# A change to a kernel

A Trainium2 kernel in raw Bass. Each change is traced through the code before it is run; then its result is given, and at the end why.

## The inputs

From the reference program:

~~~python
D_MODEL = 1024
BATCH = 1
SEQ = 1024
DEPTH = 1
DEC_BATCH = 8
DEC_SEQ = 4
PAST_LEN = 1024
PAGE_SIZE = 128
NSA_HEADS = 8
NSA_GROUPS = 2
NSA_HPG = NSA_HEADS // NSA_GROUPS
HEAD_DIM = 64
CMP_STRIDE = 16
CMP_LEN = 2 * CMP_STRIDE
CMP_HID = HEAD_DIM
SLC_BLOCK = 64
N_SEL = 16
WINDOW = 512
Q_BLOCK = 128
GLA_HEADS = 4
GLA_DK = 64
GLA_DV = 128
GLA_GATE_RANK = 16
GLA_TAU = 16.0
GLA_CHUNK = 64
D_FF = -(-8 * D_MODEL // (3 * 256)) * 256
EPS = 1e-6
NSA_Q = NSA_HEADS * HEAD_DIM
NSA_KV = 2 * NSA_GROUPS * HEAD_DIM
NSA_GATE = 3 * NSA_HEADS
GLA_QK = GLA_HEADS * GLA_DK
GLA_V = GLA_HEADS * GLA_DV
SPLIT_SIZES = (NSA_Q, NSA_KV, NSA_KV, NSA_KV, NSA_GATE, GLA_QK, GLA_QK, GLA_V, GLA_GATE_RANK, GLA_V, 2 * D_MODEL)
SPLIT_POINTS = tuple(int(s) for s in np.cumsum(SPLIT_SIZES)[:-1])
D_IN = sum(SPLIT_SIZES)
kernel_name = 'hybrid_nsa_gla_adaln_decoder_step'
~~~

The reference program's inputs, by name, type and shape:

~~~text
x_prompt: float32 [1, 1024, 1024]
x_sample: float32 [8, 4, 1024]
cache_cmp_kv: float32 [1, 80, 128, 2, 2, 64]
cache_slc_kv: float32 [1, 80, 128, 2, 2, 64]
state_win_kv: float32 [1, 8, 512, 2, 2, 64]
state_gla: float32 [1, 8, 4, 64, 128]
page_table: int32 [8, 8]
c_prompt: float32 [1, 1024]
c_sample: float32 [8, 1024]
w_ada: float32 [1, 1024, 6144]
b_ada: float32 [1, 6144]
g_pre_mix: float32 [1, 1024]
g_post_mix: float32 [1, 1024]
w_in: float32 [1, 1024, 4904]
cmp_w1_k: float32 [1, 2048, 64]
cmp_b1_k: float32 [1, 64]
cmp_w2_k: float32 [1, 64, 64]
cmp_pe_k: float32 [1, 32, 64]
cmp_w1_v: float32 [1, 2048, 64]
cmp_b1_v: float32 [1, 64]
cmp_w2_v: float32 [1, 64, 64]
cmp_pe_v: float32 [1, 32, 64]
w_gla_a2: float32 [1, 16, 256]
b_gla_a: float32 [1, 256]
gla_norm_g: float32 [1, 128]
w_nsa_o: float32 [1, 512, 1024]
w_gla_o: float32 [1, 512, 1024]
w_out: float32 [1, 1024, 1024]
g_pre_ffn: float32 [1, 1024]
g_post_ffn: float32 [1, 1024]
w_ff_gate: float32 [1, 1024, 2816]
w_ff_up: float32 [1, 1024, 2816]
w_ff_down: float32 [1, 2816, 1024]
~~~

## The kernel

This version passes the check below. Parts that the changes do not touch are left out, as marked.

~~~python
from contextlib import ExitStack
import numpy as np
import concourse.bacc as bacc
import concourse.bass as bass
from concourse import mybir
from concourse.bass_utils import run_bass_kernel_spmd
F32 = mybir.dt.float32
I32 = mybir.dt.int32
ALU = mybir.AluOpType
ACT = mybir.ActivationFunctionType
X = mybir.AxisListType.X
P = 128
D = 1024
KD = D // P
SEQ = 1024
QT = SEQ // P
NB = 8
DS = 4
ST = NB * DS
T = SEQ + ST
TT = QT + 1
# ... lines 22 to 26 left out
WIN = 512
HD = 64
HP = 4
GD = 2 * HD
GDK = 64
GDV = 128
GH = 4
# ... lines 34 to 40 left out
CL = 32
CS = 16
# ... lines 43 to 57 left out
Z_Q, Z_KC, Z_KS, Z_KW, Z_QG, Z_KG, Z_VC, Z_VS, Z_VW, Z_VG, ZU = 0, 4, 5, 6, 7, 9, 11, 12, 13, 14, 18
Z_TAIL = Z_VS
SH1, SC1, GA1, SH2, SC2, GA2 = (8 * i for i in range(6))
V_BADA, V_GPRE, V_GPOST, V_GPRE2, V_GPOST2, V_GNORM, V_B1K, V_B1V, V_N = 0, 48, 56, 64, 72, 80, 81, 82, 83
# ... lines 62 to 76 left out
def allocate(nc, ctx):
# ... lines 78 to 81 left out
    def sem(name):
        return nc.alloc_semaphore(name)
    m.sb, m.sem = sb, sem
    m.ps = ctx.enter_context(nc.psum_tensor("ps", [P, 8, 512], F32))
# ... lines 86 to 106 left out
    m.peT = sb("peT", [P, 64])
    m.ident = sb("ident", [P, P])
# ... lines 109 to 114 left out
    m.w2 = sb("compress_w2", [P, 2, P])
    m.cbias = sb("compress_bias", [P, 2])
# ... lines 117 to 120 left out
    m.ckT = held[:, 0:(1 + NB) * 64].rearrange("p (b n) -> p b n", n=64)
    m.cvt = held[0:64, 576:576 + (1 + NB) * GD].rearrange("p (b n) -> p b n", n=GD)
    z = m.zT[:, :, :].rearrange("p a b -> p (a b)")
    m.tail = z[:, Z_TAIL * T:ZU * T]
    m.vgf = m.vg[:, :, :, :].rearrange("p i h v -> p (i h v)")
    m.midw = z[:, Z_QG * T:Z_VC * T]
# ... lines 127 to 137 left out
    m.hold = z[:, Z_QG * T:Z_QG * T + 1536]
    m.w_in = [sem(f"weights_in_slot{i}") for i in range(SLOTS)]
    m.w_used = sem("weight_units_used")
# ... lines 141 to 143 left out
def w_block(w, col, rows=D, n=P):
    return w.rearrange("(k p) n -> p k n", p=P)[:, :rows // P, col:col + n]
def dyn_block(w, unit):
    return w.rearrange("(k p) n -> p k n", p=P)[:, :, bass.ds(unit * P, P)]
def product(pe, out, w, rhs, first=True, last=True):
    nk = w.shape[1]
    for k in range(nk):
        ins = pe.matmul(out, w[:, k, :], rhs(k), start=first and k == 0, stop=last and k == nk - 1)
    return ins
def load_page(sp, m, I, cache, batch, j, out, done):
    page = sp.value_load(m.pt[0:1, bass.ds(batch * NPAGE + j, 1)], min_val=0, max_val=m.n_pool - 1)
    src = I[cache][0].rearrange("n t a g d -> n t (a g d)")[bass.ds(page, 1)]
    sp.dma_start(out, src.rearrange("o t c -> t (o c)")).then_inc(done, 16)
EARLY = 16
LATER = 48 - EARLY
def load_ada_unit(e, m, I, unit, slot, done):
    e.dma_start(m.ring[:, slot], dyn_block(I["w_ada"][0], unit)).then_inc(done, 16)
def ada_product(pe, m, pair, k0=0):
    for k in range(KD):
        q = 32 * (k % 4)
        ins = pe.matmul(m.ps[q:q + 32, 7, 0:2 * P], m.cT[:, k, :], m.ring[:, 2 * pair:2 * pair + 2, k, :],
# ... lines 165 to 168 left out
        ins = pe.matmul(m.ps[:, 7, 256 + c * NCOND:256 + (c + 1) * NCOND], m.ada_rows[:, c * P:(c + 1) * P], m.fold[:, :],
                        start=True, stop=True)
    return ins
def ada_keep(act, m, unit):
    return act.activation(m.modT[:, bass.ds(unit, 2), :],
                          m.ps[:, 7, 256:256 + 2 * NCOND].rearrange("p (u c) -> p u c", c=NCOND), ACT.Copy)
def ada_rows(act, m):
    return act.activation(m.ada_rows[:, :], m.ps[:, 7, 0:2 * P], ACT.Copy)
def modulation(m, dve, a, b, step):
    def col(v, n=8):
        return m.vecT[:, v:v + n].unsqueeze(2).to_broadcast([P, n, NCOND])
    dve.tensor_tensor(m.modT[:, a:b, :], m.modT[:, a:b, :], col(V_BADA + a, b - a), ALU.add).then_inc(step, 1)
    dve.wait_ge(step, 1)
    n = 1
    for sec, g, plus in ((SC1, V_GPRE, 1.0), (GA1, V_GPOST, 0.0), (SC2, V_GPRE2, 1.0), (GA2, V_GPOST2, 0.0)):
# ... lines 184 to 190 left out
def load_first_layer(sp, w, to, g, done):
    r = slice(64 * g, 64 * g + 64)
    sp.dma_start(to[r, :, r], w[0].rearrange("(t d) h -> d t h", d=HD)).then_inc(done, 16)
def gelu_act(act, sums, x, u, bias, r, cmp_mm, g_act, g_dve):
    act.wait_ge(cmp_mm, r + 1)
    act.activation(x, sums, ACT.Identity, bias=bias).then_inc(g_act, 1)
    act.wait_ge(g_dve, 4 * r + 3 if isinstance(r, int) else r * 4 + 3)
    act.activation(u, u, ACT.Tanh, scale=0.7978845608028654).then_inc(g_act, 1)
def gelu_dve(dve, x, u, h, r, g_act, g_dve):
    dve.wait_ge(g_act, r * 2 + 1)
    dve.tensor_tensor(u, x, x, ALU.mult).then_inc(g_dve, 1)
    dve.wait_ge(g_dve, r * 4 + 1)
    dve.tensor_scalar(u, u, 0.044715, 1.0, ALU.mult, ALU.add).then_inc(g_dve, 1)
    dve.wait_ge(g_dve, r * 4 + 2)
    dve.tensor_tensor(u, u, x, ALU.mult).then_inc(g_dve, 1)
    dve.wait_ge(g_act, r * 2 + 2)
    dve.scalar_tensor_tensor(out=h, in0=u, scalar=1.0, in1=x, op0=ALU.add, op1=ALU.mult).then_inc(g_dve, 1)
def stage_prepare(m, I, O):
    nc, ps = m.nc, m.ps
    xs = m.zT[:, 0:9, 0:D]
    rows = m.work[:, 0:P]
    pes = m.work[0:64, P:2 * P]
    cr = m.work[0:NCOND, 1024:2048]
    junk = m.work[:, 2400:2400 + D]
# ... lines 215 to 222 stand in the diff
    id0, rows_T, rows_out = m.sem("ident_ready"), m.sem("rows_transposed"), m.sem("row_columns_ready")
    mod_step, rows_ok, turned_last = m.sem("modulation_steps"), m.sem("modulation_rows"), m.sem("modulation_turned")
    sq_done, ms_done, sqrt_done, xn_done = (m.sem("squares_done"), m.sem("mean_square_steps"), m.sem("rstd_ready"),
                                            [m.sem("even_x_scaled"), m.sem("odd_x_scaled")])
# ... lines 227 to 233 stand in the diff
    g_act, g_dve, out_mm = m.sem("gelu_by_act"), m.sem("gelu_by_dve"), m.sem("compressed_products")
# ... lines 235 to 276 stand in the diff
            for s in range(2):
                sp.wait_ge(m.w_used, EARLY - 4 + s + 1)
                load_query_unit(sp, m, I, s, s)
        @block.gpsimd
        def _(pool):
            pool.memset(m.narrow[:, :, 56:64], 0.0)
            pool.memset(m.narrow[:, :, RANK:32], 0.0).then_inc(id0, 1)
            pool.wait_ge(id0, 1)
            pool.memset(m.ident[:, :], 0.0).then_inc(id0, 1)
            pool.wait_ge(id0, 2)
            pool.affine_select(out=m.ident[:, :], in_=m.ident[:, :], compare_op=ALU.not_equal, fill=1.0, base=0,
                               pattern=[[-1, P]], channel_multiplier=1).then_inc(id0, 1)
            pool.wait_ge(id0, 3)
            for i, w in enumerate((w1[0], m.w2[:, 0:1, :])):
                if i:
                    pool.wait_ge(w_set[0], 2)
# ... lines 293 to 310 stand in the diff
            pe.wait_ge(vec_in, 16 * 14)
            pe.transpose(ps[:, 6, 0:V_N], rows[0:V_N, :], m.ident[0:V_N, 0:V_N])
            pe.transpose(ps[:, 6, 128:192], pes, m.ident[0:64, 0:64])
            pe.wait_ge(c_in, 32)
            for k in range(KD):
                ins = pe.transpose(ps[:, 6, 256 + 16 * k:256 + 16 * k + NCOND], cr[:, k * P:(k + 1) * P],
# ... lines 317 to 370 stand in the diff
                if g >= 4:
                    pe.wait_ge(ev_act if g % 2 == 0 else ev_dve, (g - 4) // 2 + 1)
                for e in range(2):
                    pe.wait_ge(xn_done[e], 2 * half + 2)
                for i in range(4):
                    ins = pe.transpose(ps[:, g % 4, i * P:(i + 1) * P], xs[:, 4 * half + i, j * P:(j + 1) * P],
                                       m.ident[:, :])
                ins.then_inc(xT_done, 1)
            pe.wait_ge(xn_done[0], 5)
            for j in range(KD):
                ins = pe.transpose(ps[:, 4, j * ST:(j + 1) * ST], xs[0:ST, QT, j * P:(j + 1) * P],
                                   m.ident[0:ST, 0:ST])
# ... lines 383 to 388 stand in the diff
                    load_first_layer(act, I[wa], w1[kv], g, w_ok)
                    act.dma_start(m.w2[64 * g:64 * g + 64, kv, 64 * g:64 * g + 64], I[wb][0]).then_inc(w_ok, 16)
            def square(i, n):
# ... lines 392 to 426 stand in the diff
            act.activation(rstd, rec, ACT.Sqrt).then_inc(sqrt_done, 1)
            act.wait_ge(sqrt_done, 1)
            for i in range(0, TT, 2):
                n = P if i < QT else ST
                act.activation(xs[0:n, i, :], xs[0:n, i, :], ACT.Copy, scale=rstd[0:n, i:i + 1]).then_inc(xn_done[0], 1)
            act.wait_ge(mod_step, 2)
            for g, (j, half) in enumerate(groups):
                if g % 2 == 0:
                    act.wait_ge(xT_done, g + 1)
                    act.activation(m.hT[:, j, half * 512:(half + 1) * 512], ps[:, g % 4, :], ACT.Identity,
                                   bias=m.modT[:, SH1 + j, 0:1], scale=m.modT[:, SC1 + j, 0:1]).then_inc(ev_act, 1)
        @block.vector
        def _(dve):
            dve.memset(ss, 1.0).then_inc(ms_done, 1)
            dve.memset(one, 1.0).then_inc(pos_sum, 1)
            dve.memset(m.cT[:, :, NCOND:32], 0.0)
            for w in (w1[1], m.w2[:, 1:2, :]):
                for g in range(2):
                    dve.memset(w[64 * g:64 * g + 64, :, 64 - 64 * g:128 - 64 * g], 0.0).then_inc(w_set[1], 1)
            dve.wait_ge(rows_T, 1)
            dve.tensor_copy(m.vecT[:, :], ps[:, 6, 0:V_N]).then_inc(rows_out, 1)
            dve.tensor_copy(m.peT[:, :], ps[:, 6, 128:192]).then_inc(rows_out, 1)
            dve.tensor_reduce(m.fold[:, :], m.ident[:, :].rearrange("p (j c) -> p c j", j=4)[:, 0:NCOND, :], X, ALU.add)
# ... lines 450 to 493 stand in the diff
            dve.wait_ge(turned_last, 2)
            modulation(m, dve, 0, EARLY, mod_step)
            for g, (j, half) in enumerate(groups):
                if g % 2 == 1:
                    dve.wait_ge(xT_done, g + 1)
                    dve.tensor_scalar(m.hT[:, j, half * 512:(half + 1) * 512], ps[:, g % 4, :],
                                      m.modT[:, SC1 + j, 0:1], m.modT[:, SH1 + j, 0:1], ALU.mult, ALU.add).then_inc(
                                          ev_dve, 1)
            dve.wait_ge(xT_done, 17)
            hs = m.hT[:, :, SEQ:T].rearrange("p j (b s) -> p j b s", s=DS)
            pss = ps[:, 4, 0:KD * ST].rearrange("p (j b s) -> p j b s", b=NB, s=DS)
# ... lines 505 to 509 left out
def per_batch(m, sec):
    return m.modT[:, sec:sec + 8, 1:NCOND].unsqueeze(3).to_broadcast([P, 8, NB, DS])
def load_query_unit(sp, m, I, u, slot):
    for g in range(2):
        sp.dma_start(m.ring[:, slot, :, g * HD:(g + 1) * HD],
                     w_block(I["w_in"][0], C_Q + (4 * g + u) * HD, n=HD)).then_inc(m.w_in[slot], 16)
def stage_project(m, I, O):
    nc, ps = m.nc, m.ps
# ... lines 518 to 532 left out
    w_in = I["w_in"][0]
# ... lines 534 to 560 left out
    def stores(i):
        n = P if i < QT else ST
        def rows(name, half):
            if i < QT:
                a = O[name + "_p"][0, 0].rearrange("t a g d -> t (a g d)")
                first = i * P if name != "win" else i * P - (SEQ - WIN)
                return a[first:first + P, half * GD:(half + 1) * GD]
            a = O[name + "_s"][0].rearrange("b t a g d -> b t (a g d)")
            return a[:, WIN - DS:WIN, half * GD:(half + 1) * GD] if name == "win" else a[:, :, half * GD:(half + 1) * GD]
# ... lines 570 to 572 left out
        else:
            out = [(rows("cmp", 0), kst[0:n, i % NS, 0]), (rows("cmp", 1), kst[0:n, i % NS, 3])]
        out += [(rows("slc", 0), kst[0:n, i % NS, 1]), (rows("slc", 1), m.vtm[0:n, i, 0, :])]
# ... lines 576 to 579 left out
    with nc.Block() as block:
        @block.sync
        def _(sp):
            sp.dma_start(wa2[0:RANK, :], I["w_gla_a2"][0]).then_inc(a2_in, 16)
            sp.dma_start(wa2[RANK:RANK + 1, :], I["b_gla_a"]).then_inc(a2_in, 16)
            for u in range(1, PAIRS):
                if u >= 2:
                    sp.wait_ge(made, 7 * (u - 1))
                for x in range(2):
# ... lines 589 to 591 left out
                    else:
                        sp.dma_start(m.ring[:, slot], w_block(w_in, cols[2 * u + x - QU])).then_inc(m.w_in[slot], 16)
# ... lines 594 to 601 left out
        def _(pool):
# ... lines 603 to 617 left out
            for u in range(PAIRS):
                q = sets[u % 2]
                for slot in q.slots:
                    pool.wait_ge(m.w_in[slot], 16 * (l0[slot] + 2 + u // 2))
# ... lines 622 to 631 left out
        def _(pe):
# ... lines 633 to 676 left out
            for u in range(PAIRS):
                q = sets[u % 2]
                for slot in q.slots:
                    pe.wait_ge(m.w_in[slot], 16 * (l0[slot] + 2 + u // 2))
# ... lines 681 to 808 left out
    ins = pool.affine_select(out=ap, in_=ap, compare_op=ALU.is_ge, fill=0.0, base=base, pattern=pattern,
                             channel_multiplier=mult)
    return ins
def stage_gla(m, I, O):
    nc, ps = m.nc, m.ps
    tail = m.zT[:, Z_TAIL:ZU, :].rearrange("p a b -> p (a b)")
    ogf = m.oglaT[:, :, :].rearrange("p a b -> p (a b)")
    W = m.work
# ... lines 817 to 831 left out
    ss, ms, rec, rstd = (W[:, 64 * i:64 * i + TT * GH] for i in range(4))
# ... lines 833 to 848 left out
    with nc.Block() as block:
# ... lines 850 to 865 left out
        def _(pool):
# ... lines 867 to 880 left out
            first = [(m1.rearrange("p (c t) -> p c t", c=4), [[32, 4], [1, 32]], 0, -1),
# ... lines 882 to 903 left out
        def _(pe):
            for p in range(2):
# ... lines 906 to 927 left out
                def sums(i):
                    for hh in range(2):
                        for a in range(2):
                            pe.matmul(ps[:, 4 + 2 * (i % 2) + hh, 0:P], am[:, i % 2, (2 * hh + a) * P:(2 * hh + a + 1) * P],
                                      m.vg[:, i, 2 * p + hh, :], start=a == 0, stop=False)
                    for c in range(2):
                        for hh in range(2):
                            r = slice(64 * hh, 64 * hh + 64)
                            bank = 4 + 2 * (i % 2) + hh
                            ins = pe.matmul(ps[64 * c:64 * c + 64, bank, 0:P],
                                            q[r, i * P + 64 * c:i * P + 64 * c + 64], S[r, 2 * i + c, :], start=False, stop=True)
                    ins.then_inc(o_mm, 1)
# ... lines 940 to 984 left out
        def _(act):
            for p in range(2):
                half = lambda a, h: a[:, 0:SEQ].rearrange("p (c h t) -> p c h t", h=2, t=32)[:, :, h, :]
# ... lines 988 to 1009 left out
            for i in range(TT):
# ... lines 1011 to 1014 left out
                act.activation(sqb[i % 2][0:n], m.vg[0:n, i].rearrange("p h v -> p (h v)"), ACT.Square).then_inc(sq, 1)
# ... lines 1016 to 1018 left out
            for i in range(TT):
                n = P if i < QT else ST
                act.wait_ge(oT, i + 1)
                act.activation(m.oglaT[:, :, i * P:i * P + n], ps[:, i % 4, :].rearrange("p (h t) -> p h t", h=GH)[:, :, 0:n],
                               ACT.Copy, scale=m.vecT[:, V_GNORM:V_GNORM + 1]).then_inc(ow, 1)
        @block.vector
        def _(dve):
# ... lines 1026 to 1035 left out
            for p in range(2):
# ... lines 1037 to 1054 left out
                half = lambda a, h: a[:, 0:SEQ].rearrange("p (c h t) -> p c h t", h=2, t=32)[:, :, h, :]
# ... lines 1056 to 1061 left out
                dve.tensor_tensor(half(Ko, 0), half(E2[1], 0), half(k, 0), ALU.mult).then_inc(m_done, 1)
# ... lines 1063 to 1097 left out
                dve.tensor_tensor(amS.rearrange("p (h t) -> p h t", h=2),
                                  ps[0:ST, 1:3, 0:ST],
                                  mS.unsqueeze(1).to_broadcast([ST, 2, ST]), ALU.mult).then_inc(smp, 1)
# ... lines 1101 to 1109 left out
                dve.tensor_tensor(S0, S0, decay[:, 16:24].unsqueeze(2).to_broadcast([P, NB, GDV]), ALU.mult).then_inc(smp, 1)
# ... lines 1111 to 1115 left out
            for i in range(TT):
                n = P if i < QT else ST
                dve.wait_ge(sq, i + 1)
                dve.tensor_reduce(ss[0:n, i * GH:(i + 1) * GH], sqb[i % 2][0:n].rearrange("p (h v) -> p h v", h=GH),
                                  X, ALU.add).then_inc(nrm, 1)
            dve.wait_ge(nrm, TT)
            dve.tensor_scalar(ms, ss, 1.0 / GDV, EPS, ALU.mult, ALU.add).then_inc(nrm, 1)
# ... lines 1123 to 1130 left out
def stage_compress(m, I, O):
    nc, ps = m.nc, m.ps
    w1 = [first_layer_in_ring(m), m.tail[:, 0:4096].rearrange("p (t h) -> p t h", h=P)]
    kt = [m.work[:, 1024 * i:1024 * (i + 1)].rearrange("p (t n) -> p t n", t=CS) for i in range(2)]
    x, u, h = ([m.work[:, 2048 + 128 * i + 64 * kv:2048 + 128 * i + 64 * kv + 63] for kv in range(2)] for i in range(3))
    w_set, w_ok = m.sem("prompt_block_diagonal_zeroed"), m.sem("prompt_value_weights_in")
    kt_done, cmp_mm = m.sem("prompt_tokens_laid_out"), m.sem("prompt_compress_sums")
    g_act, g_dve, out_mm = m.sem("prompt_gelu_by_act"), m.sem("prompt_gelu_by_dve"), m.sem("prompt_compressed_products")
    with nc.Block() as block:
# ... lines 1140 to 1148 left out
        def _(pool):
            for g in range(2):
                pool.memset(w1[1][64 * g:64 * g + 64, :, 64 - 64 * g:128 - 64 * g], 0.0).then_inc(w_set, 1)
# ... lines 1152 to 1155 left out
        def _(pe):
            for kv in range(2):
                if kv:
                    pe.wait_ge(w_ok, 32)
                pe.wait_ge(kt_done, 2)
# ... lines 1161 to 1163 left out
                ins.then_inc(cmp_mm, 1)
            for kv in range(2):
                pe.wait_ge(g_dve, 4 * kv + 4)
# ... lines 1167 to 1170 left out
                ins.then_inc(out_mm, 1)
        @block.scalar
        def _(act):
            act.activation(kt[1].rearrange("p t n -> p n t"),
                           m.zT[:, Z_VC, 0:SEQ].rearrange("p (n t) -> p n t", t=CS), ACT.Copy).then_inc(kt_done, 1)
# ... lines 1176 to 1178 left out
        def _(dve):
            dve.wait_ge(kt_done, 1)
            dve.tensor_copy(kt[0].rearrange("p t n -> p n t"),
                            m.zT[:, Z_KC, 0:SEQ].rearrange("p (n t) -> p n t", t=CS)).then_inc(kt_done, 1)
            for kv in range(2):
                gelu_dve(dve, x[kv], u[kv], h[kv], kv, g_act, g_dve)
                dve.wait_ge(out_mm, kv + 1)
# ... lines 1186 to 1189 left out
def stage_samples(m, I, O):
    nc, ps = m.nc, m.ps
    W, tail = m.work, m.tail
    RB = 2 * HP * DS
    BQ = P // RB
    NQ = NB // BQ
    kv = m.past
# ... lines 1197 to 1215 left out
    on, gt = W[:, 2400:2528], W[:, 2528:2592]
# ... lines 1217 to 1220 left out
    NJ = NSLC - 2
# ... lines 1222 to 1238 left out
    rows_ok, turned_last = m.sem("rest_of_modulation_rows"), m.sem("rest_of_modulation_turned")
# ... lines 1240 to 1244 left out
    with nc.Block() as block:
        @block.sync
        def _(sp):
            for s in range(4):
                load_ada_unit(sp, m, I, EARLY + s, s, ada_first[s])
            for q in range(NQ):
# ... lines 1251 to 1255 left out
                for b in range(BQ):
# ... lines 1257 to 1261 left out
                    sp.dma_start(kw[b % 2], win[:, n, :, 0:GD]).then_inc(k_in[b % 2], 16)
                    sp.dma_start(vw[:, b], win[:, n, :, GD:2 * GD]).then_inc(v_in, 16)
        @block.gpsimd
        def _(pool):
# ... lines 1266 to 1274 left out
            pool.affine_select(out=sel, in_=sel, compare_op=ALU.not_equal, fill=1.0, base=0,
                               pattern=[[-8, 3], [-1, HP], [-HP, 2], [0, HD]], channel_multiplier=1).then_inc(c_pool, 1)
# ... lines 1277 to 1286 left out
        def _(pe):
            pairs = iter(range(NA))
            def ada(n):
                for _ in range(n):
                    j = next(pairs)
                    if j:
                        pe.wait_ge(rows_ok, j)
# ... lines 1294 to 1318 left out
            for r, (q, br) in enumerate(seq):
                rows = lambda b: slice(RB * b, RB * b + RB)
# ... lines 1321 to 1375 left out
                pe.transpose(ps[:, 2, 2 * P:3 * P], on, m.ident[:, :]).then_inc(oT, 1)
            pe.wait_ge(rows_ok, NA)
            ada_turn(pe, m).then_inc(turned_last, 1)
        @block.scalar
        def _(act):
            pairs = iter(range(NA))
            def ada(n):
                for _ in range(n):
# ... lines 1384 to 1387 left out
                    ada_rows(act, m).then_inc(rows_ok, 1)
            for r, (q, br) in enumerate(seq):
# ... lines 1390 to 1400 left out
                act.activation(S[:, 0:L], ps[:, 0, 0:63] if br == 0 else S[:, 0:L], ACT.Exp, bias=nmx,
                               accum_out=den).then_inc(ex, 1)
# ... lines 1403 to 1411 left out
            ada_keep(act, m, 48 - 2).then_inc(turned_last, 1)
        @block.vector
        def _(dve):
# ... lines 1415 to 1442 left out
            for r, (q, br) in enumerate(seq):
# ... lines 1444 to 1452 left out
                if br == 0:
                    dve.tensor_reduce(nmx, ps[:, 0, 0:63], X, ALU.max, negate=True).then_inc(s_ok, 1)
                else:
# ... lines 1456 to 1464 left out
                    dve.tensor_reduce(nmx, S[:, 0:L], X, ALU.max, negate=True).then_inc(s_ok, 1)
# ... lines 1466 to 1486 left out
                dve.tensor_scalar(on, ps[:, 2, 0:GD], rden, None, ALU.mult).then_inc(on_ok, 1)
# ... lines 1488 to 1509 left out
    for ap, pattern, base, mult in ((past[:, 1024 - P:1024], [[-1, P]], 0, 1), (win[:, 0:P], [[1, P]], -1, -1),
                                    (win[:, 4 * P:5 * P], [[-1, P]], 0, 1), (cm, [[P, QT], [-CS, 64]], 1 - CL, 1)):
        pool.affine_select(out=ap, in_=ap, compare_op=ALU.is_ge, fill=NEG, base=base, pattern=pattern,
                           channel_multiplier=mult).then_inc(done, 1)
def stage_attention(m, I, O):
    nc, ps = m.nc, m.ps
    W, tail, vgf = m.work, m.tail, m.vgf
# ... lines 1517 to 1531 left out
    turned = [(h, br, qt) for h in range(HP) for br, n in ((1, QT), (2, QT), (0, 1)) for qt in range(n)]
# ... lines 1533 to 1604 left out
    with nc.Block() as block:
# ... lines 1606 to 1609 left out
        def _(pool):
            for h in range(1, HP):
                pool.tensor_scalar(m.zT[:, h, 0:SEQ], m.zT[:, h, 0:SEQ], HD ** -0.5, None, ALU.mult).then_inc(qs_ok, 1)
# ... lines 1613 to 1623 left out
            for h in range(HP):
                v = P0[h % 2].rearrange("p (c n) -> p c n", n=64)
                pool.wait_ge(sub_ok, h + 1)
                pool.tensor_tensor(v, v, mx.unsqueeze(2).to_broadcast([P, 16, 64]), ALU.subtract).then_inc(sub_done, 1)
# ... lines 1628 to 1638 left out
        def _(pe):
# ... lines 1640 to 1663 left out
            def turn(p):
                y, kt = pieces[p]
                n = 4 if kt is None else len(kt)
                for g, (bank, sem) in enumerate(((4, t4), (5, t5))):
                    if g == 0:
                        pe.wait_ge(c4, at4[p])
                    else:
                        pe.wait_ge(c5, p)
                    if kt is None:
                        pe.wait_ge(cmp_ok, y[0] + 1)
                        src = P0[y[0] % 2][:, 512 * g:512 * (g + 1)]
                    else:
                        e = e_of[y]
                        pe.wait_ge(ex, 2 * e + g + 1)
                        a = (kt[0] - keys[y][0]) * P
                        src = Pb[e % 3][:, g, a:a + n * P]
                    for j in range(n):
                        ins = pe.transpose(ps[:, bank, j * P:(j + 1) * P], src[:, j * P:(j + 1) * P], m.ident[:, :])
                    ins.then_inc(sem, 1)
            def value(p):
                y, kt = pieces[p]
# ... lines 1685 to 1723 left out
        def _(act):
# ... lines 1725 to 1727 left out
            def exponentials(y, g):
# ... lines 1729 to 1740 left out
                act.activation(Pb[e % 3][:, g, 0:n], row(y, g, n), ACT.Exp, scale=-1.0, bias=nmx[e % 4][g],
                               accum_out=den8[k % 2][:, i:i + 1]).then_inc(ex, 1)
            def copy(p, g):
                y, kt = pieces[p]
# ... lines 1745 to 1773 left out
        def _(dve):
# ... lines 1775 to 1812 left out
            def copy(p, g):
                y, kt = pieces[p]
# ... lines 1815 to 1828 left out
            def output(y):
                h, half = y[0], y[2] // 4
# ... lines 1831 to 1865 left out
def stage_merge(m, I, O):
    nc, ps = m.nc, m.ps
# ... lines 1868 to 1886 left out
    w_in, w_n, w_g = I["w_in"][0], I["w_nsa_o"][0], I["w_gla_o"][0]
    R_JOIN = ("c11", "u2", "u4", "g11", "u3", "c22", "c12", "g22", "c21", "g12", "g21")
    M_JOIN = ("c11", "u2", "u4", "u3", "c22", "c12", "c21", "ya0", "ya1", "yb0", "yb1")
    NJ, NC, NP = 11, 5, 11
    M0 = 2 * 7
    def joined_at(g, name, it=None):
# ... lines 1893 to 1906 left out
    with nc.Block() as block:
# ... lines 1908 to 2077 left out
        def _(pool):
            def sums(q, n, waits, it=None):
                for s, v in zip(q.slots, waits):
                    pool.wait_ge(m.w_in[s], v)
                pool.tensor_tensor(q.s1, q.a21, q.a22, ALU.add).then_inc(left, 1)
                pool.wait_ge(left, 4 * n + 1 if it is None else it * 8 + (4 * n + 1))
                pool.tensor_tensor(q.s2, q.s1, q.a11, ALU.subtract).then_inc(left, 1)
                pool.tensor_tensor(q.s3, q.a11, q.a21, ALU.subtract).then_inc(left, 1)
                pool.wait_ge(left, 4 * n + 2 if it is None else it * 8 + (4 * n + 2))
                pool.tensor_tensor(q.s4, q.a12, q.s2, ALU.subtract).then_inc(left, 1)
# ... lines 2088 to 2093 left out
            def write(j, jj, wait):
                pool.wait_ge(joined, wait)
                for h, (x, y) in enumerate(((c11, p), (a, c22))):
                    out = m.merged[:, j, HALF * h:HALF * (h + 1)].rearrange("p o (n t) -> p (o n) t", t=NH)
                    pool.tensor_tensor(out, x[jj], y[jj], ALU.add).then_inc(merged, 1)
# ... lines 2099 to 2113 left out
def stage_mix(m, I, O):
    nc, ps = m.nc, m.ps
# ... lines 2116 to 2123 left out
    xs = m.vg[0:ST].rearrange("p i h v -> p (i h v)")[:, 0:D]
    x_in, summed, bank = m.sem("x_rows_in"), m.sem("mix_tile_summed"), [m.sem(f"mix_bank_free{b}") for b in range(6)]
# ... lines 2126 to 2307 left out
def stage_ffn_up(m, I, O):
    nc, ps = m.nc, m.ps
# ... lines 2310 to 2333 left out
    with nc.Block() as block:
# ... lines 2335 to 2433 left out
        def _(pool):
            pool.sem_inc(gated, 1)
            def sums(q, n, load, it=None):
                at = (lambda k: 4 * n + k) if it is None else (lambda k: it * 8 + (4 * n + k))
                for s in q.slots:
                    if it is None:
                        pool.wait_ge(m.w_in[s], 16 * (l0[s] + load))
                    else:
                        pool.wait_ge(m.w_in[s], it * 16 + 16 * (l0[s] + load))
                pool.tensor_tensor(q.s1, q.a21, q.a22, ALU.add).then_inc(left, 1)
                pool.wait_ge(left, at(1))
                pool.tensor_tensor(q.s2, q.s1, q.a11, ALU.subtract).then_inc(left, 1)
                pool.tensor_tensor(q.s3, q.a11, q.a21, ALU.subtract).then_inc(left, 1)
                pool.wait_ge(left, at(2))
                pool.tensor_tensor(q.s4, q.a12, q.s2, ALU.subtract).then_inc(left, 1)
# ... lines 2449 to 2470 left out
    to = m.ring[:, slot:slot + 2].rearrange("p s k n -> p (s k n)").rearrange("p (k n) -> p k n", n=2 * P)
# ... lines 2472 to 2489 left out
def stage_ffn_down(m, I, O):
    nc, ps = m.nc, m.ps
# ... lines 2492 to 2494 left out
    sums = [(m.ring[:, 3, 0:4, :], m.ring[:, 3, 4:8, :], block4(spare[:, 0:512])),
# ... lines 2496 to 2499 left out
    rows = [m.products[:, T + D * i:T + D * (i + 1)] for i in range(4)]
# ... lines 2501 to 2730 left out
def build(nc, I, O, probe=None, upto=len(STAGES)):
# ... lines 2732 to 2741 left out
    arrays, I, O = {}, {}, {}
# ... lines 2743 to 2745 left out
        I[name] = nc.dram_tensor("in_" + name, a.shape, mybir.dt.from_np(a.dtype), kind="ExternalInput").ap()
# ... lines 2747 to 2751 left out
~~~

## The check

Each version is built for the chip and then run in the instruction-level simulator with its race detector on. The run must end, and the outputs must be finite and agree with the reference within bounds. A version can fail by a data race, a semaphore race, a deadlock, NaN or inf, wrong values, a read of memory that it has not written, or a refusal by the build. The simulator fills memory that was never written with NaN and refuses most reads of bytes that still belong to an earlier tile.

## Change 1, to the kernel above

~~~diff
--- before.py
+++ after.py
@@ -215,8 +215,6 @@
     ss, ms, rec, rstd = (m.work[:, 3432 + 16 * i:3432 + 16 * i + TT] for i in range(4))
     og = m.oglaT[:, :, :].rearrange("p a b -> p (a b)")
     w1 = [a[:, 0:4096].rearrange("p (t h) -> p t h", h=P) for a in (m.vgf, m.tail)]
-    pages = [a.rearrange("p (j c) -> p j c", c=2 * GD) for a in
-             (m.tail[:, 4096:6144], m.midw[:, 9 * T - Z_QG * T:9 * T - Z_QG * T + 2048])]
     kt = og[:, 0:2048].rearrange("p (t b n) -> p t b n", t=CS, b=2)
     x, u, h = (og[:, 2048 + P * i:2048 + P * i + 2 * 63].rearrange("p (b n) -> p b n", b=2) for i in range(3))
     vec_in, c_in, x_in = m.sem("vectors_in"), m.sem("conditions_in"), m.sem("x_in")
@@ -227,7 +225,8 @@
     xT_done, ev_act, ev_dve = m.sem("x_tiles_transposed"), m.sem("h_written_by_act"), m.sem("h_written_by_dve")
     w_set = [m.sem("key_diagonals_zeroed"), m.sem("value_diagonals_zeroed")]
     w_ok = m.sem("compress_weights_in")
-    pt_in, pages_in = m.sem("page_table_in"), [m.sem(f"past_pages_in{b}") for b in range(2)]
+    pt_in, pages_in = m.sem("page_table_in"), [[m.sem(f"past_pages_of_pair{x}_in{b}") for b in range(2)]
+                                           for x in range(NB // 2)]
     turned = [m.sem(f"pages_turned{b}") for b in range(2)]
     kt_done, cmp_mm, bias_mm, bias_done = (m.sem("tokens_laid_out"), m.sem("compress_sums"), m.sem("bias_sums"),
                                            m.sem("bias_ready"))
@@ -235,42 +234,35 @@
     groups = [(j, h) for h in range(2) for j in range(KD)]
     NP = NB // 2
     hf = m.hT[:, :, :].rearrange("p a b -> p (a b)")
-    wp = [hf[:, 4096 * kv:4096 * (kv + 1)].rearrange("p (t h) -> p t h", h=P) for kv in range(2)]
+    wp = hf[:, 0:4096].rearrange("p (t h) -> p t h", h=P)
+    pages = [[a.rearrange("p (j c) -> p j c", c=2 * GD) for a in x] for x in
+             ((m.tail[:, 4096:6144], m.midw[:, 9 * T - Z_QG * T:9 * T - Z_QG * T + 2048]), (hf[:, 4096:6144], hf[:, 6144:8192]))]
+    ROUNDS = [(it, kv) for it in range(NP) for kv in range(2)]
     pos = [m.work[:, 640 + P * kv:640 + P * (kv + 1)] for kv in range(2)]
     one = m.work[:, 900:901]
     pos_mul, pos_sum = m.sem("position_products"), m.sem("position_sums")
     assert 2 * 2 * NP == EARLY
-    def load_past(e, it, b, first):
-        if not first:
-            e.wait_ge(turned[b], it * 2)
+    def load_past(e, it, b):
+        if it >= 2:
+            e.wait_ge(turned[b], 2 * (it - 1))
         for j in range(NPAGE):
-            load_page(e, m, I, "cache_cmp_kv", it * 2 + b, j, pages[b][:, j, :], pages_in[b])
+            load_page(e, m, I, "cache_cmp_kv", it * 2 + b, j, pages[it % 2][b][:, j, :], pages_in[it][b])
     with nc.Block() as block:
         @block.sync
         def _(sp):
             sp.dma_start(m.pt[:, :], I["page_table"].rearrange("b j -> (b j)").unsqueeze(0)).then_inc(pt_in, 16)
-            for r0, a, n in ((V_BADA, I["b_ada"], 48), (V_GPRE, I["g_pre_mix"], 8), (V_GPOST, I["g_post_mix"], 8),
-                             (V_GPRE2, I["g_pre_ffn"], 8), (V_GPOST2, I["g_post_ffn"], 8)):
-                sp.dma_start(rows[r0:r0 + n, :], a.rearrange("o (a b) -> (o a) b", b=P)).then_inc(vec_in, 16)
-            sp.dma_start(rows[V_GNORM:V_GNORM + 1, :], I["gla_norm_g"]).then_inc(vec_in, 16)
-            for half in range(2):
-                c = slice(half * HD, (half + 1) * HD)
-                sp.dma_start(rows[V_B1K:V_B1K + 1, c], I["cmp_b1_k"]).then_inc(vec_in, 16)
-                sp.dma_start(rows[V_B1V:V_B1V + 1, c], I["cmp_b1_v"]).then_inc(vec_in, 16)
-                sp.dma_start(pes[0:32, c], I["cmp_pe_k"][0]).then_inc(vec_in, 16)
-                sp.dma_start(pes[32:64, c], I["cmp_pe_v"][0]).then_inc(vec_in, 16)
             sp.dma_start(cr[0:1, :], I["c_prompt"]).then_inc(c_in, 16)
             sp.dma_start(cr[1:NCOND, :], I["c_sample"]).then_inc(c_in, 16)
             sp.wait_ge(pt_in, 16)
-            def pair(it, first):
-                load_past(sp, it, 0, first)
+            load_past(sp, 0, 0)
+            for it in range(NP):
                 for s in range(4):
-                    if not first:
-                        sp.wait_ge(m.w_used, it * 4 + (s - 3))
-                    load_ada_unit(sp, m, I, it * 4 + s, s, m.w_in[s])
-            pair(0, True)
-            with sp.Fori(1, NP) as it:
-                pair(it, False)
+                    if it:
+                        sp.wait_ge(m.w_used, 4 * (it - 1) + s + 1)
+                    load_ada_unit(sp, m, I, 4 * it + s, s, m.w_in[s])
+                if it + 1 < NP:
+                    for b in range(2):
+                        load_past(sp, it + 1, b)
             sp.wait_ge(id0, 1)
             sp.dma_start(m.narrow[:, :, 0:RANK], w_block(I["w_in"][0], C_AG, n=RANK)).then_inc(m.narrow_in, 16)
             sp.dma_start(m.narrow[:, :, 32:56], w_block(I["w_in"][0], C_GN, n=24)).then_inc(m.narrow_in, 16)
@@ -293,18 +285,16 @@
                 for g in range(2):
                     pool.memset(w[64 * g:64 * g + 64, :, 64 - 64 * g:128 - 64 * g], 0.0).then_inc(w_set[0], 1)
             pool.wait_ge(pt_in, 16)
-            load_past(pool, 0, 1, True)
+            load_past(pool, 0, 1)
+            pool.dma_start(xs[:, 0:QT, :], I["x_prompt"][0].rearrange("(i p) d -> p i d", p=P)).then_inc(x_in, 16)
+            pool.dma_start(xs[0:ST, QT, :], I["x_sample"].rearrange("b s d -> (b s) d")).then_inc(x_in, 16)
             pool.wait_ge(w_ok, 128)
             pool.wait_ge(rows_out, 3)
-            pool.dma_start(xs[:, 0:QT, :], I["x_prompt"][0].rearrange("(i p) d -> p i d", p=P)).then_inc(x_in, 16)
-            pool.dma_start(xs[0:ST, QT, :], I["x_sample"].rearrange("b s d -> (b s) d")).then_inc(x_in, 16)
             for kv in range(2):
                 if kv:
-                    pool.wait_ge(pos_mul, 1)
-                pool.tensor_tensor(wp[kv], w1[kv], m.peT[:, 32 * kv:32 * kv + 32].unsqueeze(2).to_broadcast([P, CL, P]),
+                    pool.wait_ge(pos_sum, 2)
+                pool.tensor_tensor(wp, w1[kv], m.peT[:, 32 * kv:32 * kv + 32].unsqueeze(2).to_broadcast([P, CL, P]),
                                    ALU.mult).then_inc(pos_mul, 1)
-            with pool.Fori(1, NP) as it:
-                load_past(pool, it, 1, False)
         @block.tensor
         def _(pe):
             pe.wait_ge(id0, 3)
@@ -317,54 +307,51 @@
                                    m.ident[0:NCOND, 0:NCOND])
             ins.then_inc(rows_T, 1)
             pe.wait_ge(rows_out, 3)
-            def turn(kv, it):
-                first = kv == 0 and isinstance(it, int)
-                if not first:
-                    pe.wait_ge(rows_ok, it * 2 + kv)
+            def turn(r):
+                it, kv = ROUNDS[r]
+                if r:
+                    pe.wait_ge(rows_ok, r)
                 for b in range(2):
                     if kv == 0:
-                        pe.wait_ge(pages_in[b], it * 128 + 128)
+                        pe.wait_ge(pages_in[it][b], 128)
                     for j in range(NPAGE):
                         ins = pe.transpose(ps[:, 2 * b + j // 4, (j % 4) * P:(j % 4 + 1) * P],
-                                           pages[b][:, j, kv * GD:(kv + 1) * GD], m.ident[:, :])
+                                           pages[it % 2][b][:, j, kv * GD:(kv + 1) * GD], m.ident[:, :])
                     ins.then_inc(turned[b], 1)
-                if not first:
+                if r:
                     ada_turn(pe, m)
                 for s in range(2 * kv, 2 * kv + 2):
-                    pe.wait_ge(m.w_in[s], it * 16 + 16)
+                    pe.wait_ge(m.w_in[s], 16 * (it + 1))
                 ada_product(pe, m, kv).then_inc(m.w_used, 2)
-            def sums(kv, it):
-                pe.wait_ge(kt_done, it * 8 + 4 * (kv + 1))
+            def sums(r):
+                kv = ROUNDS[r][1]
+                pe.wait_ge(kt_done, 4 * (r + 1))
                 for t in range(CL):
-                    ins = pe.matmul(ps[:, 4, 0:2 * 63], w1[kv][:, t, :], kt[:, t % CS, :, t // CS:t // CS + 63],
+                    ins = pe.matmul(ps[:, 4 + kv, 0:2 * 63], w1[kv][:, t, :], kt[:, t % CS, :, t // CS:t // CS + 63],
                                     start=t == 0, stop=t == CL - 1)
                 ins.then_inc(cmp_mm, 1)
-            def outs(kv, it):
-                pe.wait_ge(g_dve, it * 8 + 4 * (kv + 1))
-                if kv == 0:
-                    ins = pe.matmul(ps[:, 5, 0:2 * 63], m.w2[:, 0, :], h, start=True, stop=True)
+            def outs(r):
+                pe.wait_ge(g_dve, 4 * (r + 1))
+                if ROUNDS[r][1] == 0:
+                    ins = pe.matmul(ps[:, 6, 0:2 * 63], m.w2[:, 0, :], h, start=True, stop=True)
                 else:
                     for b in range(2):
-                        ins = pe.matmul(ps[0:63, 5, b * P:(b + 1) * P], h[:, b, :], m.w2[:, 1, :], start=True, stop=True)
+                        ins = pe.matmul(ps[0:63, 6, b * P:(b + 1) * P], h[:, b, :], m.w2[:, 1, :], start=True, stop=True)
                 ins.then_inc(out_mm, 1)
-            turn(0, 0)
-            pe.wait_ge(w_ok, 128)
-            sums(0, 0)
-            pe.wait_ge(pos_sum, 3)
-            for kv in range(2):
-                ins = pe.matmul(ps[:, 6, 400 + kv:401 + kv], pos[kv], one, start=True, stop=True)
-            ins.then_inc(bias_mm, 1)
-            turn(1, 0)
-            outs(0, 0)
-            sums(1, 0)
-            with pe.Fori(1, NP) as it:
-                turn(0, it)
-                outs(1, it - 1)
-                sums(0, it)
-                turn(1, it)
-                outs(0, it)
-                sums(1, it)
-            outs(1, NP - 1)
+            for r in range(2 * NP):
+                turn(r)
+                if r >= 2:
+                    outs(r - 2)
+                if r == 0:
+                    pe.wait_ge(w_ok, 128)
+                sums(r)
+                if r == 1:
+                    pe.wait_ge(pos_sum, 3)
+                    for kv in range(2):
+                        ins = pe.matmul(ps[:, 6, 400 + kv:401 + kv], pos[kv], one, start=True, stop=True)
+                    ins.then_inc(bias_mm, 1)
+            outs(2 * NP - 2)
+            outs(2 * NP - 1)
             pe.wait_ge(rows_ok, 2 * NP)
             ada_turn(pe, m).then_inc(turned_last, 1)
             for g, (j, half) in enumerate(groups):
@@ -383,6 +370,16 @@
             ins.then_inc(xT_done, 1)
         @block.scalar
         def _(act):
+            for r0, a, n in ((V_BADA, I["b_ada"], 48), (V_GPRE, I["g_pre_mix"], 8), (V_GPOST, I["g_post_mix"], 8),
+                             (V_GPRE2, I["g_pre_ffn"], 8), (V_GPOST2, I["g_post_ffn"], 8)):
+                act.dma_start(rows[r0:r0 + n, :], a.rearrange("o (a b) -> (o a) b", b=P)).then_inc(vec_in, 16)
+            act.dma_start(rows[V_GNORM:V_GNORM + 1, :], I["gla_norm_g"]).then_inc(vec_in, 16)
+            for half in range(2):
+                c = slice(half * HD, (half + 1) * HD)
+                act.dma_start(rows[V_B1K:V_B1K + 1, c], I["cmp_b1_k"]).then_inc(vec_in, 16)
+                act.dma_start(rows[V_B1V:V_B1V + 1, c], I["cmp_b1_v"]).then_inc(vec_in, 16)
+                act.dma_start(pes[0:32, c], I["cmp_pe_k"][0]).then_inc(vec_in, 16)
+                act.dma_start(pes[32:64, c], I["cmp_pe_v"][0]).then_inc(vec_in, 16)
             for kv, (wa, wb) in enumerate((("cmp_w1_k", "cmp_w2_k"), ("cmp_w1_v", "cmp_w2_v"))):
                 act.wait_ge(w_set[kv], 4)
                 for g in range(2):
@@ -392,35 +389,36 @@
                 act.wait_ge(sq_done, i)
                 act.activation(junk[0:n, :].unsqueeze(1), xs[0:n, bass.ds(i, 1), :], ACT.Square,
                                accum_out=ss[0:n, bass.ds(i, 1)]).then_inc(sq_done, 1)
-            def round_(kv, it):
+            def gelu(r):
+                kv = ROUNDS[r][1]
+                if r == 0:
+                    act.wait_ge(bias_done, 2)
+                else:
+                    act.wait_ge(g_dve, 4 * r)
+                gelu_act(act, ps[:, 4 + kv, 0:2 * 63].rearrange("p (b n) -> p b n", b=2), x, u, m.cbias[:, kv:kv + 1],
+                         r, cmp_mm, g_act, g_dve)
+            for r in range(2 * NP):
+                if r:
+                    act.wait_ge(cmp_mm, r)
                 for b in range(2):
-                    act.wait_ge(turned[b], it * 2 + (kv + 1))
+                    act.wait_ge(turned[b], r + 1)
                     act.activation(kt[:, :, b, 0:32].rearrange("p t n -> p n t"),
                                    ps[:, 2 * b, :].rearrange("p (n t) -> p n t", t=CS), ACT.Copy).then_inc(kt_done, 1)
-                act.wait_ge(m.w_used, it * 4 + 2 * (kv + 1))
-                if not (kv == 0 and isinstance(it, int) and it == 0):
-                    ada_keep(act, m, it * 4 + (2 * kv - 2))
+                act.wait_ge(m.w_used, 2 * (r + 1))
+                if r:
+                    ada_keep(act, m, 2 * (r - 1))
                 ada_rows(act, m).then_inc(rows_ok, 1)
-                if isinstance(it, int) and it == 0:
-                    if kv == 0:
-                        act.wait_ge(bias_done, 2)
-                    else:
-                        act.wait_ge(x_in, 32)
-                        act.wait_ge(ms_done, 1)
-                        act.activation(junk, xs[:, 0, :], ACT.Square, accum_out=ss[:, 0:1]).then_inc(sq_done, 1)
-                        for i in (1, 2):
-                            square(i, P)
-                else:
-                    square(it * 2 + (kv + 1), ST if isinstance(it, int) and 2 * it + kv + 1 == QT else P)
-                gelu_act(act, ps[:, 4, 0:2 * 63].rearrange("p (b n) -> p b n", b=2), x, u, m.cbias[:, kv:kv + 1],
-                         it * 2 + kv, cmp_mm, g_act, g_dve)
-            for kv in range(2):
-                round_(kv, 0)
-            with act.Fori(1, NP - 1) as it:
-                round_(0, it)
-                round_(1, it)
-            for kv in range(2):
-                round_(kv, NP - 1)
+                if r:
+                    gelu(r - 1)
+                if r == 1:
+                    act.wait_ge(x_in, 32)
+                    act.wait_ge(ms_done, 1)
+                    act.activation(junk, xs[:, 0, :], ACT.Square, accum_out=ss[:, 0:1]).then_inc(sq_done, 1)
+                    for i in (1, 2):
+                        square(i, P)
+                elif r:
+                    square(r + 1, ST if r + 1 == QT else P)
+            gelu(2 * NP - 1)
             act.wait_ge(turned_last, 1)
             ada_keep(act, m, EARLY - 2).then_inc(turned_last, 1)
             act.wait_ge(ms_done, 3)
@@ -450,44 +448,44 @@
             dve.tensor_copy(m.cT[:, :, 0:NCOND],
                             ps[:, 6, 256:384].rearrange("p (k c) -> p k c", c=16)[:, :, 0:NCOND]).then_inc(rows_out, 1)
             dve.wait_ge(rows_out, 3)
-            def lay_out(kv, it):
+            def lay_out(r):
+                if r:
+                    dve.wait_ge(cmp_mm, r)
                 for b in range(2):
-                    dve.wait_ge(turned[b], it * 2 + (kv + 1))
+                    dve.wait_ge(turned[b], r + 1)
                     dve.tensor_copy(kt[:, :, b, 32:64].rearrange("p t n -> p n t"),
                                     ps[:, 2 * b + 1, :].rearrange("p (n t) -> p n t", t=CS)).then_inc(kt_done, 1)
-            def write(kv, it):
-                dve.wait_ge(out_mm, it * 2 + (kv + 1))
+            def write(r):
+                it, kv = ROUNDS[r]
+                dve.wait_ge(out_mm, r + 1)
                 if kv == 0:
-                    dve.tensor_scalar(m.ckT[:, bass.ds(it * 2 + 1, 2), 0:63],
-                                      ps[:, 5, 0:2 * 63].rearrange("p (b n) -> p b n", b=2), 0.5, None, ALU.mult)
+                    dve.tensor_scalar(m.ckT[:, 2 * it + 1:2 * it + 3, 0:63],
+                                      ps[:, 6, 0:2 * 63].rearrange("p (b n) -> p b n", b=2), 0.5, None, ALU.mult)
                 else:
-                    dve.tensor_scalar(m.cvt[0:63, bass.ds(it * 2 + 1, 2), :],
-                                      ps[0:63, 5, 0:2 * P].rearrange("p (b n) -> p b n", b=2), 0.5, None, ALU.mult)
+                    dve.tensor_scalar(m.cvt[0:63, 2 * it + 1:2 * it + 3, :],
+                                      ps[0:63, 6, 0:2 * P].rearrange("p (b n) -> p b n", b=2), 0.5, None, ALU.mult)
             def bias():
                 for kv in range(2):
                     dve.wait_ge(pos_mul, kv + 1)
-                    dve.tensor_reduce(pos[kv], wp[kv].rearrange("p t h -> p h t"), X, ALU.add).then_inc(pos_sum, 1)
+                    dve.tensor_reduce(pos[kv], wp.rearrange("p t h -> p h t"), X, ALU.add).then_inc(pos_sum, 1)
                 dve.wait_ge(bias_mm, 1)
                 dve.tensor_tensor(m.cbias[:, :], ps[:, 6, 400:402], m.vecT[:, V_B1K:V_B1K + 2], ALU.add).then_inc(
                     bias_done, 2)
-            def pair(it, first):
-                lay_out(0, it)
-                if first:
+            for r in range(2 * NP):
+                lay_out(r)
+                if r >= 2:
+                    write(r - 2)
+                if r == 1:
                     bias()
-                else:
-                    write(1, it - 1)
-                gelu_dve(dve, x, u, h, it * 2, g_act, g_dve)
-                lay_out(1, it)
-                write(0, it)
-                gelu_dve(dve, x, u, h, it * 2 + 1, g_act, g_dve)
-            pair(0, True)
-            with dve.Fori(1, NP) as it:
-                pair(it, False)
+                if r:
+                    gelu_dve(dve, x, u, h, r - 1, g_act, g_dve)
+            write(2 * NP - 2)
+            gelu_dve(dve, x, u, h, 2 * NP - 1, g_act, g_dve)
             dve.wait_ge(sq_done, TT)
             dve.tensor_scalar(ms, ss, 1.0 / D, EPS, ALU.mult, ALU.add).then_inc(ms_done, 1)
             dve.wait_ge(ms_done, 2)
             dve.reciprocal(rec, ms).then_inc(ms_done, 1)
-            write(1, NP - 1)
+            write(2 * NP - 1)
             dve.wait_ge(sqrt_done, 1)
             for i in range(1, TT, 2):
                 dve.tensor_scalar(xs[:, i, :], xs[:, i, :], rstd[:, i:i + 1], None, ALU.mult).then_inc(xn_done[1], 1)
~~~

### Trace

1. Hunks in order.
   - `pages` leaves its old place.
   - `pages_in` grows from 2 semaphores to 4 x 2.
   - `wp` becomes one 4096-column view of `hT`. `pages` becomes two sets: the old pair in `tail`/`midw`, and a new pair in `hf[:, 4096:8192]`. `load_past` waits on `turned` only from `it >= 2`.
   - SP unrolls the pairs and takes over b=1 for pairs 1 to 3; the vector-row DMAs move to ACT.
   - Pool issues the x loads earlier and reuses `wp` behind `pos_sum >= 2`.
   - PE is unrolled to rounds r = 0..7. Sums alternate banks 4 and 5, outs move to bank 6 and trail by two rounds.
   - ACT and DVE run gelu one round late.

2. Extents. `hT` is 8 x 1056 = 8448 columns. `wp` takes 0:4096 and the odd pages 4096:6144 and 6144:8192, all inside and disjoint. The even pages sit at tail 4096:6144 and z 9T:9T+2048, below 11T. `xs` ends at 8T+1024, below 9T, so the earlier x load meets no page. `w1[1]` is tail 0:4096. No printed line of this stage touches rows 0 to 8 of `zT` before the x load; aliases set in the left-out lines of `allocate` cannot be checked.

3. Do page loads overwrite pages still being read? For it=2, `e.wait_ge(turned[b], 2 * (it - 1))` asks for 2. `turned[b]` rises once per round, so 2 means both halves of pair 0 were transposed. For it=3 it asks 4, which is pair 1 finished. Pair 1 goes into `hT`, which nothing used. Each `pages_in[it][b]` receives 8 x 16 = 128 once, and PE waits for 128, so no DMA of another pair can fill that count. The Trainium skill's DMA page warns of exactly such sharing in flight; separate semaphores avoid it.

4. Can SP lock up? At it=0 it loads ada slots 0 to 3, then pair 1. At it=1 it waits for `w_used` 1, 2, 3, 4, which rounds 0 and 1 provide (2 each), then loads pair 2 behind `turned >= 2`, also met by round 1. At it=2 it waits for 5..8, from rounds 2 and 3, whose pages and weights are already issued. At it=3 it waits for 9..12, from rounds 4 and 5, whose inputs were issued at it=1 and it=2. The tail waits 13 and 14 come from round 6. Each `w_in[s]` still gets 4 x 16 before the query units, and PE's `16 * (it + 1)` matches.

5. Vector rows: 5 + 1 + 8 = 14 DMAs on ACT, and PE waits `16 * 14`. They precede `act.wait_ge(w_set[kv], 4)`, whose increments come from Pool and DVE memsets that wait on nothing from ACT. `rows` and `pes` are the same bytes under the same names.

6. Is `wp` overwritten while DVE reduces it? `pos_sum` gets 1 from the `one` memset, 2 from the first reduce and 3 from the second. All are on DVE in that order, so Pool's wait for 2 means the first reduce is done. DVE's second reduce waits for `pos_mul` 2. PE waits for 3 before the bias matmuls. Operands are all SBUF on Pool, legal.

7. First rounds. r=0: PE transposes into banks 0..3, `turned` = 1, product, `w_used` = 2, then waits `kt_done` 4. ACT copies banks 0 and 2, DVE banks 1 and 3, giving 4; ACT gives `rows_ok` 1. Then `cmp_mm` = 1. r=1: PE waits `rows_ok` 1 and turns. Since `sums(0)` had `kt_done` 4, DVE's reads of banks 1 and 3 are over as well. ACT copies, keeps unit 0, gives `rows_ok` 2, then enters `gelu(0)` and waits `bias_done`. DVE lays out, then enters `bias()`. PE has `kt_done` 8, so it runs sums(1), waits `pos_sum` 3, and sends `bias_mm`. DVE finishes the bias and ACT proceeds. No cycle: both laid out before blocking.

8. Middle, r=4. PE turn(4) needs `rows_ok` 4, given by ACT in round 3 before its gelu(2). `outs(2)` waits `g_dve` 12, that is gelu_dve(2), which DVE runs in round 3 after write(1). That needs `out_mm` 2 from `outs(1)`, in PE round 3. sums(4) waits `kt_done` 20. DVE's `cmp_mm` 4 and ACT's come from sums(3). `kt` is therefore not rewritten before sums(3) has read it, and no later increment can fill 20 early, since round 5 copies wait for `cmp_mm` 5.

9. Bank 4 or 5: is sums(r) written over gelu(r-2)'s source? PE round r runs `outs(r - 2)` first, behind `g_dve` 4(r-1). That count lies behind both activations of gelu(r-2), so ACT has read the bank. In the meantime ACT reads the other bank, so no collision.

10. Bank 6. outs(q) waits for gelu_dve(q), which stands after write(q-1) on DVE, so the earlier result has been read. For outs(0), gelu_dve(0) stands after `bias()`, which read columns 400:402. The starting transposes in bank 6 were read before `rows_out` 3. The Trainium skill's PSUM page says `first_mm` clears the bank's written bits but not data; nothing in bank 6 accumulates across matmuls, so that does no harm.

11. `x`, `u`, `h`. gelu(r) starts behind `g_dve >= 4r`, so gelu_dve(r-1) has left `x` and `u`. `h` is rewritten by gelu_dve(r) after write(r-1), which waits `out_mm` r: PE has read the old `h`. At the end write(6) precedes gelu_dve(7). Counts: `g_act` 2r+1, 2r+2 and `g_dve` 4r+1..4r+4 agree with r as the round number.

12. Bank 7. turn(r) behind `rows_ok` r writes after ACT's `ada_rows` of round r-1, and ACT keeps and copies only after `w_used` 2(r+1). The unit `2 * (r - 1)` runs 0..12, and `EARLY - 2` = 14 follows. All 16 units are filled.

13. Squares. r=1 does tiles 0, 1, 2; r=2..6 do 3..7; r=7 does 8 with ST rows. `sq_done` reaches 9 = TT, each behind its predecessor, so `junk` is serialised. `x_in` 32 depends only on Pool.

14. Last trips. After round 7: PE outs(6) at `g_dve` 28, given in DVE round 7 behind write(5). DVE write(6), then gelu_dve(7) needs ACT `gelu(7)`, which waits 28: met. outs(7) at 32, then `rows_ok` 8. DVE waits `sq_done` 9, later write(7) at `out_mm` 8. The x transposes into banks 0..3 come after `kt_done` 32; bank 4 after gelu(6). `hT` writes follow those transposes, hence the last turn of odd pages, and the `wp` reads ended before `bias_done`.

15. Six more semaphores are allocated. The Trainium skill gives 256 per core; the total over the left-out lines cannot be formed, so no failure can be claimed.

16. Forecast: no fault is found on the printed lines. The riskiest new access is bank 6 shared by bias and successive outs, closed by `pe.wait_ge(g_dve, 4 * (r + 1))` together with the place of `write(r - 2)` before `gelu_dve` on DVE. The remaining doubt is the semaphore total. The version is expected to pass.

Verdict before the run: it passes the check (chance of passing: 86 in 100).

### Result

The version passed the check. It also gave the right result on a Trainium2 chip.

## Why change 1 passed

A near version failed with a semaphore race:

~~~text
SemaphoreRace: PE (I-1034) waits for semaphore $133 past_pages_in0 >= 128, which can be met by SP (I-69) (incremented it to 16), SP (I-83) (incremented it to 32), SP (I-97) (incremented it to 48), SP (I-111) (incremented it to 64), SP (I-125) (incremented it to 80), SP (I-139) (incremented it to 96), SP (I-153) (incremented it to 112), SP (I-167) (incremented it to 128) and also by SP (I-125) (incremented it to 80), SP (I-139) (incremented it to 96), SP (I-153) (incremented it to 112), SP (I-167) (incremented it to 128), SP (I-185) (incremented it to 144), SP (I-199) (incremented it to 160), SP (I-213) (incremented it to 176), SP (I-227) (incremented it to 192): on hardware the wait may pass [cut]
~~~

From that version to this one:

~~~diff
--- before.py
+++ after.py
@@ -226,5 +226,6 @@
     w_set = [m.sem("key_diagonals_zeroed"), m.sem("value_diagonals_zeroed")]
     w_ok = m.sem("compress_weights_in")
-    pt_in, pages_in = m.sem("page_table_in"), [m.sem(f"past_pages_in{b}") for b in range(2)]
+    pt_in, pages_in = m.sem("page_table_in"), [[m.sem(f"past_pages_of_pair{x}_in{b}") for b in range(2)]
+                                           for x in range(NB // 2)]
     turned = [m.sem(f"pages_turned{b}") for b in range(2)]
     kt_done, cmp_mm, bias_mm, bias_done = (m.sem("tokens_laid_out"), m.sem("compress_sums"), m.sem("bias_sums"),
@@ -246,5 +247,5 @@
             e.wait_ge(turned[b], 2 * (it - 1))
         for j in range(NPAGE):
-            load_page(e, m, I, "cache_cmp_kv", it * 2 + b, j, pages[it % 2][b][:, j, :], pages_in[b])
+            load_page(e, m, I, "cache_cmp_kv", it * 2 + b, j, pages[it % 2][b][:, j, :], pages_in[it][b])
     with nc.Block() as block:
         @block.sync
@@ -313,5 +314,5 @@
                 for b in range(2):
                     if kv == 0:
-                        pe.wait_ge(pages_in[b], 128 * (it + 1))
+                        pe.wait_ge(pages_in[it][b], 128)
                     for j in range(NPAGE):
                         ins = pe.transpose(ps[:, 2 * b + j // 4, (j % 4) * P:(j % 4 + 1) * P],
@@ -393,8 +394,11 @@
                 if r == 0:
                     act.wait_ge(bias_done, 2)
+                else:
+                    act.wait_ge(g_dve, 4 * r)
                 gelu_act(act, ps[:, 4 + kv, 0:2 * 63].rearrange("p (b n) -> p b n", b=2), x, u, m.cbias[:, kv:kv + 1],
                          r, cmp_mm, g_act, g_dve)
             for r in range(2 * NP):
-                act.wait_ge(cmp_mm, r)
+                if r:
+                    act.wait_ge(cmp_mm, r)
                 for b in range(2):
                     act.wait_ge(turned[b], r + 1)
~~~

The weak point is page loading. `load_past` now waits on `turned[b]` only from `it >= 2`, so SP issues pair 1 for b=0 while pair 0 for b=0 may still be in flight. The data is safe, since pair 1 goes to `hf[:, 4096:6144]`; the completion count was not.

In the near version both pairs incremented `pages_in[b]`, and PE waited for `128 * (it + 1)`. The message shows it: `past_pages_in0 >= 128` can be met by SP I-69 to I-167, the eight loads of pair 0, and also by a mix of I-125 to I-167 with I-185 to I-227, the first four loads of pair 1 (increments nine to twelve of that semaphore). PE could then transpose pages that had not landed.

This version gives each pair its own `pages_in[it][b]`. It receives 8 x 16 = 128 and no more, so `pe.wait_ge(pages_in[it][b], 128)` needs every load. The diff also adds `act.wait_ge(g_dve, 4 * r)`, which holds the write of `x` in `gelu(r)` behind the last read of `x` in `gelu_dve(r-1)`; the message does not report that gap. The new `if r:` only drops a wait for 0. The DMA page warns that two DMAs in flight on one semaphore can fill each other's count, and the message shows it: where a wait counts DMA increments, an increment that it does not count must be ordered after that wait or after the increments that it counts.

The kernel before the change shared one semaphore per b, but `e.wait_ge(turned[b], it * 2)` kept the next pair from being issued until PE had passed the earlier wait.

The trace in hindsight. Step 3 decided it: it counted 8 x 16 = 128 on each `pages_in[it][b]` and named the sharing of a semaphore in flight as the danger, which is the near version's failure. One clause of step 13 is too strong: `x_in` does not depend only on Pool, since the x loads stand behind `pool.wait_ge(pt_in, 16)`, which SP's first DMA meets; no cycle follows from it. The recounts agree: 14 vector DMAs give 224, `w_used` stands at 14 after round 6, `g_dve` reaches 32, `sq_done` reaches 9, and six semaphores are added. Step 2 left aliases in `allocate` open and step 15 left the semaphore total open; the pass shows that the semaphores fit and that the simulator met no conflict from the aliases, and the right result on the chip agrees.

To carry over. When a prefetch drops the wait that kept one group of DMAs behind the consumer of the last, check whether both groups increment one semaphore; a threshold on it may be met by a mix, so each group in flight needs its own, unless the wait takes the total of all groups in flight, or the later group's increments are ordered after that wait or after the increments that it counts.
